# Folding the new-token bias one-hot into the decode bucket buffers, with one bias matmul per token and a later token-list load schedule

A Trainium2 kernel in raw Bass, reviewed for correctness before it was run.

## The reference

~~~python
import math
import jax, jax.numpy as jnp
from jax import lax
import numpy as np
D_MODEL = 1024
BATCH = 1
SEQ = 512
DEPTH = 1
DEC_BATCH = 8
DEC_SEQ = 4
PAST_LEN = 4096
PAGE_SIZE = 128
N_META = 16
D_CONV = D_MODEL // 2
CONV_W = 31
N_HEADS = 8
HEAD_DIM = 64
D_ATTN = N_HEADS * HEAD_DIM
IDX_HEADS = 8
IDX_DIM = 64
TOP_K_MAX = 256
N_BUCKETS = 32
MAX_EXACT = N_BUCKETS // 2
REL_MAX_DIST = 128
D_FF = 2816
FFN_CONV_W = 3
Q_BLOCK = 64
EPS = 1e-6
ATTN_SCALE = HEAD_DIM ** -0.5
IDX_SCALE = (IDX_HEADS * IDX_DIM) ** -0.5
N_IN = 2 * D_CONV + 3 * D_ATTN + IDX_HEADS * IDX_DIM + IDX_DIM + IDX_HEADS + 2 * D_MODEL
kernel_name = 'hybrid_conformer_dsa_convffn_step'
def rms_norm(x, g):
    xf = x.astype(jnp.float32)
    y = xf * lax.rsqrt(jnp.mean(xf * xf, axis=-1, keepdims=True) + EPS)
    return (y * g.astype(jnp.float32)).astype(x.dtype)
def layer_norm(x, g, b):
    xf = x.astype(jnp.float32)
    mu = jnp.mean(xf, axis=-1, keepdims=True)
    var = jnp.mean(jnp.square(xf - mu), axis=-1, keepdims=True)
    y = (xf - mu) * lax.rsqrt(var + EPS)
    return (y * g.astype(jnp.float32) + b.astype(jnp.float32)).astype(x.dtype)
def causal_dwconv(x_ext, w, b):
    c = x_ext.shape[-1]
    out = lax.conv_general_dilated(x_ext, w[:, None, :].astype(x_ext.dtype), window_strides=(1,),
                                   padding='VALID', dimension_numbers=('NWC', 'WIO', 'NWC'),
                                   feature_group_count=c)
    return out + b
def split_in(p):
    sizes = [2 * D_CONV, D_ATTN, D_ATTN, D_ATTN, IDX_HEADS * IDX_DIM, IDX_DIM, IDX_HEADS, D_MODEL, D_MODEL]
    cuts = [int(c) for c in np.cumsum(sizes)[:-1]]
    return jnp.split(p, cuts, axis=-1)
def rel_bucket(rel):
    n = jnp.maximum(rel, 0)
    nf = jnp.maximum(n, 1).astype(jnp.float32)
    large = MAX_EXACT + (jnp.log(nf / MAX_EXACT) / math.log(REL_MAX_DIST / MAX_EXACT)
                         * (N_BUCKETS - MAX_EXACT)).astype(jnp.int32)
    large = jnp.minimum(large, N_BUCKETS - 1)
    return jnp.where(n < MAX_EXACT, n, large)
def indexer_topk(q_idx, w_idx, k_idx, q_pos, n_keep):
    s = jax.nn.relu(jnp.einsum('bqhd,bld->bqhl', q_idx.astype(jnp.float32), k_idx.astype(jnp.float32)))
    score = jnp.einsum('bqhl,bqh->bql', s, w_idx.astype(jnp.float32)) * IDX_SCALE
    key_pos = jnp.arange(k_idx.shape[1])
    score = jnp.where(key_pos[None, None, :] <= q_pos[None, :, None], score, -jnp.inf)
    _, idx = lax.top_k(score, n_keep)
    return idx
def sparse_attention(q, k_sel, v_sel, key_pos, q_pos, rel_bias):
    rel = q_pos[None, :, None] - key_pos
    bias = jnp.moveaxis(rel_bias[rel_bucket(rel)], -1, 2).astype(jnp.float32)
    logits = jnp.einsum('bqhd,bqkhd->bqhk', q, k_sel).astype(jnp.float32) * ATTN_SCALE + bias
    logits = jnp.where((rel >= 0)[:, :, None, :], logits, -jnp.inf)
    p = jax.nn.softmax(logits, axis=-1).astype(v_sel.dtype)
    return jnp.einsum('bqhk,bqkhd->bqhd', p, v_sel)
def take_rows(rows, idx):
    return jax.vmap(lambda r, i: r[i])(rows, idx)
def make_prompt_attend(rel_bias):
    def attend(q, k, v, qi, ki, wi):
        b, t = q.shape[:2]
        n_keep = min(TOP_K_MAX, t // 4)
        def block(args):
            qb, qib, wib, qpos = args
            idx = indexer_topk(qib, wib, ki, qpos, n_keep)
            return sparse_attention(qb, take_rows(k, idx), take_rows(v, idx), idx, qpos, rel_bias)
        meta_out = block((q[:, :N_META], qi[:, :N_META], wi[:, :N_META], jnp.arange(N_META)))
        n_tok = t - N_META
        nb = n_tok // Q_BLOCK
        def to_blocks(a):
            return jnp.moveaxis(a[:, N_META:].reshape((b, nb, Q_BLOCK) + a.shape[2:]), 1, 0)
        qpos = (N_META + jnp.arange(n_tok)).reshape(nb, Q_BLOCK)
        outs = lax.map(block, (to_blocks(q), to_blocks(qi), to_blocks(wi), qpos))
        outs = jnp.moveaxis(outs, 0, 1).reshape(b, n_tok, N_HEADS, HEAD_DIM)
        return jnp.concatenate([meta_out, outs], axis=1)
    return attend
def make_sample_attend(cache_k, cache_v, cache_ik, page_table, rel_bias):
    def attend(q, k, v, qi, ki, wi):
        b, s = q.shape[:2]
        qpos = PAST_LEN + jnp.arange(s)
        ki_past = cache_ik[page_table].reshape(b, PAST_LEN, IDX_DIM)
        ki_all = jnp.concatenate([ki_past, ki.astype(ki_past.dtype)], axis=1)
        n_keep = min(TOP_K_MAX, (PAST_LEN + s) // 4)
        idx = indexer_topk(qi, wi, ki_all, qpos, n_keep)
        is_new = (idx >= PAST_LEN)[..., None, None]
        pi = jnp.minimum(idx, PAST_LEN - 1)
        phys = jax.vmap(lambda pt, i: pt[i // PAGE_SIZE])(page_table, pi)
        off = pi % PAGE_SIZE
        ni = jnp.clip(idx - PAST_LEN, 0, s - 1)
        k_sel = jnp.where(is_new, take_rows(k, ni), cache_k[phys, off].astype(k.dtype))
        v_sel = jnp.where(is_new, take_rows(v, ni), cache_v[phys, off].astype(v.dtype))
        return sparse_attention(q, k_sel, v_sel, idx, qpos, rel_bias)
    return attend
def trunk_layer(x, conv_past, ffn_past, attend, p):
    (g_attn, w_in, conv_w, conv_b, ln_g, ln_b, w_a_out, q_g, k_g, w_b_out, w_o,
     g_ffn, w_up, fcw, fcb, w_down) = p
    b, t, _ = x.shape
    xn = rms_norm(x, g_attn)
    a_in, q, k, v, qi, ki, wi, ga, gb = split_in(xn @ w_in)
    glu = a_in[..., :D_CONV] * jax.nn.sigmoid(a_in[..., D_CONV:])
    glu_ext = jnp.concatenate([conv_past.astype(glu.dtype), glu], axis=1)
    h = layer_norm(causal_dwconv(glu_ext, conv_w, conv_b), ln_g, ln_b)
    y_a = jax.nn.silu(h) @ w_a_out
    q = rms_norm(q.reshape(b, t, N_HEADS, HEAD_DIM), q_g)
    k = rms_norm(k.reshape(b, t, N_HEADS, HEAD_DIM), k_g)
    v = v.reshape(b, t, N_HEADS, HEAD_DIM)
    qi = qi.reshape(b, t, IDX_HEADS, IDX_DIM)
    o = attend(q, k, v, qi, ki, wi)
    y_b = o.reshape(b, t, D_ATTN) @ w_b_out
    x = x + (jax.nn.sigmoid(ga) * y_a + jax.nn.sigmoid(gb) * y_b) @ w_o
    xn2 = rms_norm(x, g_ffn)
    up = xn2 @ w_up
    a_up, b_up = up[..., :D_FF], up[..., D_FF:]
    a_ext = jnp.concatenate([ffn_past.astype(a_up.dtype), a_up], axis=1)
    a_c = causal_dwconv(a_ext, fcw, fcb)
    x = x + (jax.nn.silu(a_c) * b_up) @ w_down
    return x, k, v, ki, glu_ext[:, -(CONV_W - 1):], a_ext[:, -(FFN_CONV_W - 1):]
def setup_inputs(seed: int = 0) -> dict:
    key = jax.random.key(seed)
    ks = jax.random.split(key, 32)
    n_pages = PAST_LEN // PAGE_SIZE
    n_used = DEC_BATCH * n_pages
    n_pool = n_used + n_used // 4
    def nrm(k, shape, s):
        return jax.random.normal(k, shape, jnp.float32) * s
    return {
        'x_prompt': nrm(ks[0], (BATCH, SEQ, D_MODEL), 1.0),
        'x_sample': nrm(ks[1], (DEC_BATCH, DEC_SEQ, D_MODEL), 1.0),
        'cache_k': nrm(ks[2], (DEPTH, n_pool, PAGE_SIZE, N_HEADS, HEAD_DIM), 1.0),
        'cache_v': nrm(ks[3], (DEPTH, n_pool, PAGE_SIZE, N_HEADS, HEAD_DIM), 1.0),
        'cache_idx_k': nrm(ks[4], (DEPTH, n_pool, PAGE_SIZE, IDX_DIM), 1.0),
        'page_table': jax.random.permutation(ks[5], n_pool)[:n_used].reshape(DEC_BATCH, n_pages).astype(jnp.int32),
        'state_conv': nrm(ks[6], (DEPTH, DEC_BATCH, CONV_W - 1, D_CONV), 0.5),
        'state_ffn_conv': nrm(ks[7], (DEPTH, DEC_BATCH, FFN_CONV_W - 1, D_FF), 1.0),
        'meta_tokens': nrm(ks[8], (N_META, D_MODEL), 1.0),
        'g_attn_norm': 1.0 + nrm(ks[9], (DEPTH, D_MODEL), 0.02),
        'w_in': nrm(ks[10], (DEPTH, D_MODEL, N_IN), D_MODEL ** -0.5),
        'conv_w': nrm(ks[11], (DEPTH, CONV_W, D_CONV), CONV_W ** -0.5),
        'conv_b': nrm(ks[12], (DEPTH, D_CONV), 0.02),
        'conv_ln_g': 1.0 + nrm(ks[13], (DEPTH, D_CONV), 0.02),
        'conv_ln_b': nrm(ks[14], (DEPTH, D_CONV), 0.02),
        'w_a_out': nrm(ks[15], (DEPTH, D_CONV, D_MODEL), D_CONV ** -0.5),
        'q_norm_g': 1.0 + nrm(ks[16], (DEPTH, HEAD_DIM), 0.02),
        'k_norm_g': 1.0 + nrm(ks[17], (DEPTH, HEAD_DIM), 0.02),
        'rel_bias': nrm(ks[18], (N_BUCKETS, N_HEADS), 0.5),
        'w_b_out': nrm(ks[19], (DEPTH, D_ATTN, D_MODEL), D_ATTN ** -0.5),
        'w_o': nrm(ks[20], (DEPTH, D_MODEL, D_MODEL), D_MODEL ** -0.5),
        'g_ffn_norm': 1.0 + nrm(ks[21], (DEPTH, D_MODEL), 0.02),
        'w_up': nrm(ks[22], (DEPTH, D_MODEL, 2 * D_FF), D_MODEL ** -0.5),
        'ffn_conv_w': nrm(ks[23], (DEPTH, FFN_CONV_W, D_FF), FFN_CONV_W ** -0.5),
        'ffn_conv_b': nrm(ks[24], (DEPTH, D_FF), 0.02),
        'w_down': nrm(ks[25], (DEPTH, D_FF, D_MODEL), D_FF ** -0.5),
    }
def reference(x_prompt, x_sample, cache_k, cache_v, cache_idx_k, page_table, state_conv, state_ffn_conv,
              meta_tokens, g_attn_norm, w_in, conv_w, conv_b, conv_ln_g, conv_ln_b, w_a_out,
              q_norm_g, k_norm_g, rel_bias, w_b_out, w_o, g_ffn_norm, w_up, ffn_conv_w, ffn_conv_b, w_down):
    b = x_prompt.shape[0]
    xp = jnp.concatenate([jnp.broadcast_to(meta_tokens[None].astype(x_prompt.dtype), (b, N_META, D_MODEL)),
                          x_prompt], axis=1)
    xs = x_sample
    p_k, p_v, p_ik, p_cv, p_fc = [], [], [], [], []
    s_k, s_v, s_ik, s_cv, s_fc = [], [], [], [], []
    prompt_attend = make_prompt_attend(rel_bias)
    for l in range(DEPTH):
        params = (g_attn_norm[l], w_in[l], conv_w[l], conv_b[l], conv_ln_g[l], conv_ln_b[l], w_a_out[l],
                  q_norm_g[l], k_norm_g[l], w_b_out[l], w_o[l], g_ffn_norm[l], w_up[l],
                  ffn_conv_w[l], ffn_conv_b[l], w_down[l])
        conv0 = jnp.zeros((b, CONV_W - 1, D_CONV), xp.dtype)
        ffn0 = jnp.zeros((b, FFN_CONV_W - 1, D_FF), xp.dtype)
        xp, k1, v1, ik1, cv1, fc1 = trunk_layer(xp, conv0, ffn0, prompt_attend, params)
        p_k.append(k1); p_v.append(v1); p_ik.append(ik1); p_cv.append(cv1); p_fc.append(fc1)
        sample_attend = make_sample_attend(cache_k[l], cache_v[l], cache_idx_k[l], page_table, rel_bias)
        xs, k2, v2, ik2, cv2, fc2 = trunk_layer(xs, state_conv[l], state_ffn_conv[l], sample_attend, params)
        s_k.append(k2); s_v.append(v2); s_ik.append(ik2); s_cv.append(cv2); s_fc.append(fc2)
    y_prompt = xp[:, N_META:]
    y_sample = xs
    return (y_prompt, y_sample,
            jnp.stack(p_k), jnp.stack(p_v), jnp.stack(p_ik), jnp.stack(p_cv), jnp.stack(p_fc),
            jnp.stack(s_k), jnp.stack(s_v), jnp.stack(s_ik), jnp.stack(s_cv), jnp.stack(s_fc))
_drawn_inputs = setup_inputs
def setup_inputs(seed=0):
    import zlib
    import numpy as np
    out = dict(_drawn_inputs(seed))
    spreads = {}
    factors = {'conv_b': 4.132,
     'conv_ln_g': 6.946,
     'conv_ln_b': 8.0,
     'q_norm_g': 8.0,
     'k_norm_g': 8.15,
     'g_ffn_norm': 2.707,
     'ffn_conv_b': 5.733,
     'rel_bias': 3.137}
    for name, (base, spread) in spreads.items():
        noise = np.random.default_rng([zlib.crc32(name.encode()), seed]).standard_normal(out[name].shape)
        drawn = base * np.exp(spread * noise) if base else spread * noise
        out[name] = __import__('jax').numpy.asarray(drawn.astype(out[name].dtype))
    for name, factor in factors.items():
        out[name] = (out[name] * factor).astype(out[name].dtype)
    return out
~~~

## The kernel before

This version passed the check below.

Parts that the change does not touch are left out, as marked.

~~~python
from contextlib import ExitStack
import numpy as np
import concourse.bass as bass
from concourse import mybir
F32 = mybir.dt.float32
F32R = mybir.dt.float32r
F16 = mybir.dt.float16
I32 = mybir.dt.int32
U32 = mybir.dt.uint32
ALU = mybir.AluOpType
ACT = mybir.ActivationFunctionType
AX = mybir.AxisListType
D_MODEL, SEQ, DEC_BATCH, DEC_SEQ = 1024, 512, 8, 4
PAST_LEN, PAGE_SIZE, N_META = 4096, 128, 16
D_CONV, CONV_W, N_HEADS, HEAD_DIM = 512, 31, 8, 64
IDX_DIM, TOP_K, N_BUCKETS, REL_MAX_DIST = 64, 256, 32, 128
D_FF, FFN_CONV_W, EPS = 2816, 3, 1e-6
ATTN_SCALE = HEAD_DIM ** -0.5
IDX_SCALE = (N_HEADS * IDX_DIM) ** -0.5
NS = DEC_BATCH * DEC_SEQ
NPR = SEQ + N_META
T = NS + NPR
HALF = T // 2
P = 128
NT = -(-T // P)
ROWS = [min(P, T - P * r) for r in range(NT)]
KM = D_MODEL // P
KC = D_CONV // P
NF = D_FF // P
KEEP_PROMPT = min(TOP_K, NPR // 4)
KEEP_SAMPLE = TOP_K
BIG = 1e30
NPAGE = PAST_LEN // PAGE_SIZE
SUB = P // NPAGE
JT = PAST_LEN // P
SEGS = 4
REACH = 480
TOEP = REACH + P
EXT = CONV_W - 1
GLU = EXT + NPR
GLU_T = GLU + DEC_BATCH * (EXT + DEC_SEQ)
FEXT = FFN_CONV_W - 1
AEXT = FEXT + NPR
AEXT_T = AEXT + DEC_BATCH * (FEXT + DEC_SEQ)
COL_A, COL_G, COL_Q, COL_K, COL_V = 0, 512, 1024, 1536, 2048
COL_QI, COL_KW, COL_GA, COL_GB = 2560, 3072, 3144, 4168
KW = IDX_DIM + N_HEADS
PACK = {}
def _pack_layout():
    at = 0
    for name, width in (("ident", P), ("ones", P), ("tri", P), ("segsum", P), ("pick", NS), ("place", P), ("unplaced", 1), ("iota16", 16), ("page_of", 1),
                        ("sub_key", 1), ("sub_row", 1), ("jrow", JT), ("neg", TOEP), ("pos", TOP_K),
                        ("newmask", NS), ("own", 8 * NS), ("spread", 8 * NS), ("bucket_lo", 1), ("bucket_hi", 1), ("head_of", N_HEADS), ("token_of", 16)):
        PACK[name] = (at, at + width)
        at += width
    return at
PACK_W = _pack_layout()
def bucket_of(n):
    if n < 16:
        return max(n, 0)
    large = 16 + int(np.floor(np.log(n / 16) / np.log(REL_MAX_DIST / 16) * 16 + 1e-9))
    return min(large, N_BUCKETS - 1)
def shape_constants():
    pack = np.zeros((P, PACK_W), np.float32)
    part = np.arange(P)
    def put(name, value):
        a, b = PACK[name]
        value = np.asarray(value, np.float32)
        pack[: value.shape[0], a:b] = value
    put("ident", np.eye(P))
    put("ones", np.ones((P, P)))
    put("tri", part[:, None] < part[None, :])
    put("segsum", part[:, None] // SEGS == part[None, :] // SEGS)
    put("pick", part[:, None] == SEGS * np.arange(NS)[None, :])
    put("place", SEGS * np.arange(NS)[:, None] == part[None, :])
    put("unplaced", np.where(part % SEGS == 0, 0.0, -BIG)[:, None])
    put("iota16", np.tile(np.arange(16), (P, 1)))
    put("page_of", (part // SUB)[:, None])
    put("sub_key", ((part % SUB) * JT)[:, None])
    put("sub_row", (part % SUB)[:, None])
    put("jrow", np.tile(np.arange(JT), (P, 1)))
    put("neg", np.where(part[:, None] + REACH - np.arange(TOEP)[None, :] < 0, -BIG, 0.0))
    put("pos", np.tile(np.arange(TOP_K), (P, 1)))
    row, key = np.arange(NS)[:, None], np.arange(NS)[None, :]
    put("newmask", np.where((row // DEC_SEQ == key // DEC_SEQ) & (key <= row), 0.0, -BIG))
    own = np.zeros((NS, DEC_BATCH, N_HEADS, DEC_SEQ))
    spread = np.zeros((NS, NS, N_HEADS))
    for t in range(NS):
        own[t, t // DEC_SEQ, :, t % DEC_SEQ] = 1
        spread[t, t, :] = 1
    put("own", own.reshape(NS, -1))
    put("spread", spread.reshape(NS, -1))
    buckets = np.array([bucket_of(n) for n in range(1024)])
    lows = np.array([np.argmax(buckets == k) for k in range(N_BUCKETS)], np.float64)
    highs = np.append(lows[1:], 1e9)
    put("bucket_lo", lows[:, None])
    put("bucket_hi", highs[:, None])
    put("head_of", part[:, None] % N_HEADS == np.arange(N_HEADS)[None, :])
    put("token_of", part[:, None] // N_HEADS == np.arange(16)[None, :])
    toep = np.zeros((N_BUCKETS + 1, TOEP + P - 1), np.float32)
    for m in range(TOEP + P - 1):
        n = m - (P - 1)
        toep[bucket_of(n) if n >= 0 else N_BUCKETS, m] = 1
    new = np.zeros((N_BUCKETS, NS, NS), np.float32)
    for q in range(NS):
        for k in range(NS):
            new[bucket_of(max(q - k, 0)), q, k] = 1
    return pack, toep, new.reshape(N_BUCKETS, NS * NS)
class InOrder:
    def __init__(self, engine, own):
        self.engine, self.own, self.count = engine, own, {}
    def __call__(self, instruction, sem=None, free=False):
        sem = self.own if sem is None else sem
        if isinstance(sem, tuple):
            instruction.then_inc(sem[0], 1)
            if not free:
                self.engine.wait_ge(*sem)
            return
        instruction.then_inc(sem, 1)
        self.count[id(sem)] = self.count.get(id(sem), 0) + 1
        if not free:
            self.engine.wait_ge(sem, self.count[id(sem)])
def build(nc, IN, OUT):
    ctx = ExitStack()
    with ctx:
        build_in(nc, IN, OUT, ctx)
def build_in(nc, IN, OUT, ctx):
    def sem(name):
        return ctx.enter_context(nc.semaphore(name))
    def scratch(name, shape, dt=F32):
        return nc.dram_tensor(name, shape, dt, kind="Internal").ap()
# ... lines 132 to 137 left out
    class Place:
        def __init__(self, at, size):
            self.at, self.end = at, at + size
        def __call__(self, name, shape, dt=F32):
            n = int(np.prod(shape[1:])) * (2 if dt == F16 else 4)
            t = nc.alloc_sbuf_tensor_at(name, shape, dt, offset=self.at)
            self.at += -(-n // 32) * 32
# ... lines 145 to 147 left out
    XN = region(KM * T * 4)
    WR = region(2 * 16384)
    LONG = region(17920 + 10240 + 11232 + 33600)
    QKT, VN, IDX, ATT = LONG, LONG + 17920, LONG + 28160, LONG + 39392
    M1 = region(KM * T * 4)
    SGB = region(KM * T * 4)
    SEL = region(4 * T * 4)
    SA = region(26700)
    pack = fixed("pack", [P, PACK_W])
    cols = fixed("cols", [P, 240])
    g64 = fixed("g64", [P, 2, HEAD_DIM])
# ... lines 159 to 166 left out
    newm = fixed("newm", [NS, 3 * NS])
    relpad = fixed("relpad", [N_BUCKETS, 248])
    spare = fixed("spare", [P, 64])
    relb = fixed("relb", [N_BUCKETS + 1, N_HEADS])
    def C(name, n=P):
        a, b = PACK[name]
        return pack[0:n, a:b]
    ident, ones = C("ident"), C("ones")
    conv_col = cols[:, 0:KC * 34].rearrange("p (c k) -> p c k", k=34)
# ... lines 176 to 192 left out
    rows_conv, rows_ffn, rows_norm = q("rows_conv", [34, D_CONV]), q("rows_ffn", [4, D_FF]), q("rows_norm", [2, D_MODEL])
    toep_hot, toep_row = q("toep_hot", [N_BUCKETS + 1, TOEP + P - 1]), q("toep_row", [N_HEADS, TOEP + P - 1])
    q = Place(ATT, 33600)
    kraw = q("kraw", [P, JT * IDX_DIM])
    kselT = [q(f"kselT{i}", [P, JT // 2, P]) for i in range(2)]
    prod = q("prod", [P, JT, NS])
    qis = q("qis", [P, DEC_BATCH, 2, NS])
    wB = q("wB", [P, DEC_BATCH, N_HEADS * DEC_SEQ])
    q = Place(ATT, 33600)
    gluT = q("gluT", [P, KC, GLU_T])
    hT = q("hT", [P, KC, T])
    sig = q("sig", [P, T])
    stn = q("stn", [120, 2, 512])
    cvo = q("cvo", [120, 512])
    q = Place(ATT, 33600)
    toep = q("toep", [P, N_HEADS, TOEP])
    pr = [q(f"pr{i}", [P, T]) for i in range(2)]
    pT = q("pT", [P, NT, P])
    hotk = [q("hotk0", [N_BUCKETS, 4 * TOP_K])]
    psnew = q("psnew", [NS, P])
    q = Place(M1, KM * T * 4)
    m1 = q("m1", [P, KM, T])
    sgb = Place(SGB, KM * T * 4)("sgb", [P, KM, T])
    x2T = Place(SGB, KM * T * 4)("x2T", [P, KM, T])
    q = Place(M1, 2 * KM * T * 4)
    q = Place(SGB, KM * T * 4)
    scoreT = q("scoreT", [P, NS, JT])
    ta, tb, tc = q("ta", [P, NS * JT]), q("tb", [P, NS * JT]), q("tc", [P, NS * JT])
    sel = Place(SEL, 4 * T * 4)("sel", [P, 4, T])
    compared = Place(IDX, 11232)("compared", [P, NT - 1, T])
    TAPS_A = 16
    diag_w = [nc.alloc_sbuf_tensor_at(f"diag_w{i}", [P, TAPS_A - i, P], F32, offset=SA + 8448 + TAPS_A * P * 4 * i) for i in range(2)]
    tapped = [nc.alloc_sbuf_tensor_at(f"tapped{i}", [P, T], F32, offset=at) for i, at in enumerate((SA + 8448 + CONV_W * P * 4, IDX + (NT - 1) * T * 4))]
    HOT = P // 2
    q = Place(IDX, 11232)
    hot_a, hot_b = [q("hot_a0", [P, HOT, 16], F16)], [q("hot_b0", [P, HOT, 48], F16)]
    q = Place(SA, 26700)
    hot_a.append(q("hot_a1", [P, HOT, 16], F16))
    hot_b.append(q("hot_b1", [P, HOT, 48], F16))
    q = Place(SA, 26700)
    segS = q("segS", [P, 1024 + NS])
    junk = q("junk", [P, 1024 + NS])
    qdup = nc.alloc_sbuf_tensor_at("qdup", [NS, N_HEADS, 2, IDX_DIM], F32, offset=q.at)
    srel = [q(f"srel{i}", [P, T]) for i in range(2)]
    nat = [q(f"nat{i}", [P, 512]) for i in range(2)]
    natsq = q("natsq", [P, 512])
    kinat = q("kinat", [P, NT, IDX_DIM + KW])
    q = Place(SA, 26700)
    ksel = [q(f"ksel{i}", [P, 2, 512]) for i in range(2)]
    vsel += [q(f"vsel{i}", [P, 2, 512]) for i in range(2, 4)]
    qB = q("qB", [P, DEC_SEQ, 512])
    q = Place(XN, KM * T * 4)
    ksel += [q(f"ksel{i}", [P, 2, 512]) for i in range(2, 4)]
    lts = q("lts", [P, 288])
    negs = q("negs", [P, 288])
    psT = q("psT", [P, 2, 16, 4 * N_HEADS])
    ovm = q("ovm", [P, 512])
    lnew = q("lnew", [NS, 2 * P])
    q = Place(WR + 16384, 16384)
    tokB = [q(f"tokB{i}", [N_BUCKETS, 4 * TOP_K]) for i in range(2)]
    newhot = q("newhot", [N_BUCKETS, NS * NS])
    hotk.append(q("hotk1", [N_BUCKETS, 4 * TOP_K]))
    hi_at, lo_at = Place(XN, KM * T * 4), Place(M1, KM * T * 4)
    xnH, xnL = hi_at("xnH", [P, KM, T], F32R), lo_at("xnL", [P, KM, T], F32R)
    wraw, wlo, whi = [], [], []
    for i in range(3):
        at = LONG + 16384 * i
        wraw.append(nc.alloc_sbuf_tensor_at(f"wraw{i}", [P, 2048], F32, offset=at))
        wlo.append(nc.alloc_sbuf_tensor_at(f"wlo{i}", [P, 2048], F32R, offset=at))
        whi.append(nc.alloc_sbuf_tensor_at(f"whi{i}", [P, 2048], F32R, offset=at + 8192))
    q = Place(SEL, 4 * T * 4 + 26700)
    atail = q("atail", [P, NF, 18])
    fst = q("fst", [P, NF, 16])
    ychunk = [nc.alloc_sbuf_tensor_at(f"ychunk{i}", [P, NT, P], F32, offset=q.at + NT * P * 4 * i) for i in range(2)]
    acv = [q(f"acv{i}", [P, T]) for i in range(2)]
    aext = [q(f"aext{i}", [P, AEXT_T]) for i in range(2)]
    tile = T * 4
    spots = [WR + tile * i for i in range(32768 // tile)]
    spots += [LONG + 49152 + tile * i for i in range((72992 - 49152) // tile)]
    spots += [q.at + tile * i for i in range((q.end - q.at) // tile)]
    EARLY_HI = len(spots) - NF
# ... lines 274 to 300 left out
    G = [nc.alloc_psum_tensor(f"G{i}", [P, 2, 512], F32) for i in range(2)]
    TB = nc.alloc_psum_tensor("TB", [P, 2, 512], F32)
    UB = nc.alloc_psum_tensor("UB", [P, 2, 512], F32)
    w_in = IN["w_in"][0].rearrange("(k p) n -> p k n", p=P)
    w_up = IN["w_up"][0].rearrange("(k p) n -> p k n", p=P)
    w_dn = IN["w_down"][0].rearrange("(k p) n -> p k n", p=P)
    def ring(i, k, n):
        return wring[i % 2][:, 0:k * n].rearrange("p (k n) -> p k n", n=n)
    blocks = [(name, KM, n, [(0, n, w_in[:, :, c:c + n])]) for name, c, n in
              (("qi", COL_QI, 512), ("kw", COL_KW, KW), ("v", COL_V, 512), ("ga0", COL_GA, 512), ("q", COL_Q, 512), ("k", COL_K, 512),
               ("a", COL_A, 512), ("g", COL_G, 512), ("ga1", COL_GA + 512, 512),
               ("gb0", COL_GB, 512), ("gb1", COL_GB + 512, 512))]
    blocks.append(("ya", KC, D_MODEL, [(0, D_MODEL, IN["w_a_out"][0].rearrange("(k p) n -> p k n", p=P))]))
    blocks.append(("yb", KC, D_MODEL, [(0, D_MODEL, IN["w_b_out"][0].rearrange("(k p) n -> p k n", p=P))]))
    w_o = IN["w_o"][0].rearrange("(k p) n -> p k n", p=P)
    blocks += [(f"wo{i}", KM, 512, [(0, 512, w_o[:, :, 512 * i:512 * i + 512])]) for i in range(2)]
    HALF_F = NF // 2
# ... lines 318 to 320 left out
    for i in range(len(fblocks)):
        f_loads.append((f_loads[i - 3] if i >= 3 else 0) + 16 * len(fblocks[i][2]))
    def fview(buf, i):
        k, n, _ = fblocks[i]
# ... lines 325 to 327 left out
    DURING_PAGES = [("v", r) for r in range(NT)] + [("ga", n) for n in range(4)]
# ... lines 329 to 348 left out
    for i in range(len(blocks)):
        loads_at.append((loads_at[i - 2] if i >= 2 else 0) + 16 * len(blocks[i][3]))
    g_ready, g_freed = sem("g_ready"), [sem("g_freed0"), sem("g_freed1")]
    s_pack, s_rows, s_misc = sem("s_pack"), sem("s_rows"), sem("s_misc")
# ... lines 353 to 355 left out
    names = """cols_ready cols_done toep_ready toep_done toep_scr toep_loaded x_sq x_scaled x_trans xn_done qk_nat
# ... lines 357 to 359 left out
        st_ready st_done cvo_ready cvo_done cvo_stored ln_sq ln_mm ln_ready silu_done at_max at_prob at_trans
        at_pT at_pv at_o new_lg new_done hotk_ready hotk_used grp_lt grp_scaled grp_max grp_exp grp_prob grp_pt
        grp_ptd pv_used new_used pv_masked ov_ready ov_done at_rinv psT_clear pr_clear yb_done x2_sq x2_mm
        xn2_done fst_ready fst_done fst_loaded ua_in ua_conv ua_silu xres_loaded y_trans y_nat tail_trans
# ... lines 364 to 366 left out
    S = {n: sem(n) for n in names}
# ... lines 368 to 377 left out
    EARLY_KEYS = 8
    AT_HOT = {0: 0, 1: 1, 2: 2, 3: 3, 12: 4, 14: 5, 29: 6, 30: 7}
    AT_BIAS = {1: 0, 2: 1, 3: 2, 4: 3, 28: 4, 29: 5, 30: 6, 31: 7}
    AT_LOGITS, AT_PROBS, AT_VALUES, AT_OUT = {8: 0, 32: 1}, {9: 0, 33: 1}, {11 + i: i for i in range(16)}, {27: 0}
# ... lines 382 to 408 left out
    X_PIECES = sum(len(x_rows(r)) for r in range(NT))
    CONV_ROWS = [(GLU - EXT, GLU, ())]
# ... lines 411 to 413 left out
    GROUP = DEC_BATCH // 2
    COMPARE = 32
    SLOTS = [("q", r) for r in range(NT)] + [("k", r) for r in range(NT)]
# ... lines 417 to 441 left out
    PE_CONV, POOL_CHUNK, DVE_CHUNK = 2, 2, 3
# ... lines 443 to 454 left out
    def _(sp):
        sp.dma_start(pack[:, :], IN["c_pack"]).then_inc(s_pack, 16)
        for dst, src in ((rows_norm[0:1, :], IN["g_attn_norm"]), (rows_norm[1:2, :], IN["g_ffn_norm"]),
                         (rows_conv[0:CONV_W, :], IN["conv_w"][0]), (rows_conv[31:32, :], IN["conv_b"]),
# ... lines 459 to 462 left out
        for i in range(SUB):
            sp.dma_start(page_i[i::SUB, :], IN["page_table"].rearrange("b n -> n b"), allow_slow_non_contiguous=True).then_inc(s_misc, 16)
        for i, name in enumerate(("q_norm_g", "k_norm_g")):
            sp.dma_start(g64[:, i, :], bass.AP(IN[name].tensor, 0, [[0, P], [1, HEAD_DIM]])).then_inc(s_misc, 16)
        def lists(b):
            sp.wait_ge(S["list_ready"], 2 * (b + 1))
# ... lines 469 to 472 left out
        for i, (name, k, n, parts) in enumerate(blocks):
# ... lines 474 to 490 left out
            if name == "wo1":
# ... lines 492 to 495 left out
                ready(sp, ("yb", 0))
                sp.dma_start(fstn[:, :], IN["state_ffn_conv"][0].rearrange("b e c -> (b e) c")).then_inc(S["fst_loaded"], 16)
            if i >= 2:
                sp.wait_ge(g_ready, last_use[blocks[i - 2][0]] + 1)
# ... lines 500 to 512 left out
    def _(pe):
# ... lines 514 to 754 left out
        for stage in range(2):
# ... lines 756 to 759 left out
            for i, (a, b) in enumerate(halves()):
                for c in range(KC):
                    src = hT[:, c, a:b] if stage == 0 else gluT[:, c, a:b]
                    last = pe.matmul(UB[:, i, 0:b - a], ones, src, start=(c == 0), stop=(c == KC - 1))
            last.then_inc(S["ln_mm"], 1)
            for n in range(4 + 2 * stage, 6 + 2 * stage):
# ... lines 766 to 769 left out
        def logits(a):
# ... lines 771 to 774 left out
            for c in range(0, seen, 512):
# ... lines 776 to 778 left out
                if r:
                    pe.matmul(x, ident[:, 0:rows], sel[:, r - 1, NS + c:NS + d], start=False, stop=False)
                last = pe.matmul(x, ident[:, 0:rows], toep[:, h, TOEP - u0 - d:TOEP - u0 - c][:, ::-1], start=False, stop=True)
            last.then_inc(g_ready, 1)
        def turn_probs(a):
# ... lines 784 to 789 left out
            for k in range(r + 1):
                last = pe.transpose(UB[0:ROWS[k], 0, k * step:k * step + rows], pr[a % 2][0:rows, k * P:k * P + ROWS[k]],
                                    ident[0:rows, 0:rows])
            last.then_inc(S["at_trans"], 1)
# ... lines 794 to 800 left out
            for k in range(r + 1):
                last = pe.matmul(TB[lo:lo + 64, 0, 0:rows], vnat[0:ROWS[k], k, h * 64:(h + 1) * 64], pT[0:ROWS[k], k, 0:rows],
                                 start=(k == 0), stop=(k == r))
            last.then_inc(S["at_pv"], 1)
        pe.wait_ge(S["cvo_done"], len(CONV_ROWS))
        for h in range(N_HEADS):
            lo = 64 * (h % 2)
            last = pe.matmul(TB[0:NS, h % 2, h // 2 * NS:(h // 2 + 1) * NS], kT[lo:lo + 64, h // 2, 0:NS], qT[lo:lo + 64, h // 2, 0:NS], start=True, stop=True)
        last.then_inc(S["new_lg"], 1)
        pe.wait_ge(S["new_done"], 1)
        pe.wait_ge(S["toep_loaded"], 16)
        def bias(b):
            g, bb = b // GROUP, b % GROUP
            pe.wait_ge(S["hotk_ready"], b + 1)
            if bb == 0 and g:
                pe.wait_ge(S["pv_masked"], g)
            for qq in range(DEC_SEQ):
                i = DEC_SEQ * bb + qq
                last = pe.matmul(UB[:, 1, 0:TOP_K], relpad[:, 120 - 8 * i:248 - 8 * i], hotk[b % 2][:, qq * TOP_K:(qq + 1) * TOP_K],
                                 start=(i == 0), stop=(i == 15))
            last.then_inc(S["hotk_used"], 1)
            if bb == GROUP - 1:
                for i in range(16):
                    tt = 16 * g + i
                    pe.matmul(UB[:, 1, TOP_K:TOP_K + NS], relpad[:, 120 - 8 * i:248 - 8 * i], newhot[:, tt * NS:(tt + 1) * NS],
                              start=(i == 0), stop=(i == 15))
        def group_logits(g):
            rows = slice(g * P, (g + 1) * P)
            pe.wait_ge(S["qk_done"], 16 * (g + 1))
            if g:
                pe.wait_ge(S["ov_done"], g)
            for c in range(2):
                pe.transpose(TB[:, 1, c * P:(c + 1) * P], lgat[:, g, c, :], ident)
            pe.transpose(TB[:, 1, 256:288], lnew[:, rows], ident[0:NS, 0:NS])
            pe.matmul(TB[:, 1, 300:301], C("spread", NS)[:, rows], nold[0:NS], start=True, stop=True)
            pe.matmul(TB[:, 1, 304:336], C("spread", NS)[:, rows], newneg[:, :], start=True, stop=True).then_inc(S["grp_lt"], 1)
        def group_probs(g):
            pe.wait_ge(S["grp_prob"], g + 1)
            for c in range(2):
                pe.transpose(TB[:, 1, c * P:(c + 1) * P], lts[:, c * P:(c + 1) * P], ident)
            pe.transpose(TB[0:NS, 1, 256:384], lts[:, 256:288], ident).then_inc(S["grp_pt"], 1)
        def values_sum(i):
            g, il = i // 16, i % 16
            if il == 0:
                pe.wait_ge(S["grp_ptd"], g + 1)
                pe.matmul(UB[:, 1, :], psnew[:, :], vnat[0:NS, 0, :], start=True, stop=False, skip_group_check=True).then_inc(S["new_used"], 1)
            buf, arrived, count = value_buffer(i)
            pe.wait_ge(arrived, count)
            at = 32 * (il // 4)
            for c in range(2):
                last = pe.matmul(UB[at:at + 32, 1, :], psT[:, c, il, :], buf[:, c, :], start=False, stop=(il == 15 and c == 1), skip_group_check=True)
            last.then_inc(S["pv_used"], 1)
        def group_out(g):
            pe.wait_ge(S["pv_masked"], g + 1)
            for c in range(KC):
                last = pe.matmul(TB[:, 1, c * 16:(c + 1) * 16], ovm[:, c * P:(c + 1) * P], C("token_of"), start=True, stop=True)
            last.then_inc(S["ov_ready"], 1)
        pe.wait_ge(S["newhot_loaded"], 16)
        pe.wait_ge(S["relpad_done"], 2)
        logits(0)
        logits(1)
        for a in range(NT * N_HEADS):
            turn_probs(a)
            if a + 2 < NT * N_HEADS:
                logits(a + 2)
            weighted_sum(a)
            if a in AT_BIAS:
                bias(AT_BIAS[a])
            if a in AT_LOGITS:
                group_logits(AT_LOGITS[a])
            if a in AT_PROBS:
                group_probs(AT_PROBS[a])
            if a in AT_VALUES:
                values_sum(AT_VALUES[a])
            if a in AT_OUT:
                group_out(AT_OUT[a])
        pe.wait_ge(S["at_o"], NT * N_HEADS)
        pe.wait_ge(S["at_pT"], NT * N_HEADS)
        for i in range(1 + max(AT_VALUES.values()), NS):
            values_sum(i)
        group_out(1)
# ... lines 882 to 886 left out
        def square_sum(n):
            pe.wait_ge(S["x2_sq"], n + 1)
            for i, (a, b) in enumerate(halves()):
                last = pe.matmul(UB[:, i, 0:b - a], ones, sq560[:, a:b], start=(n == 0), stop=(n == KM - 1))
            last.then_inc(S["x2_mm"], 1)
        for n in range(KM):
            out, w = begin(("wo", n)), weights(("wo", n), KM, 512)
            for i, (a, b) in enumerate(halves()):
                for k in range(KM):
                    last = pe.matmul(out[:, i, 0:b - a], w[:, k, (n % 4) * P:(n % 4 + 1) * P], m1[:, k, a:b], start=(k == 0), stop=(k == KM - 1))
                    for r in range(NT if k == 0 else 0):
                        t0, rows = tiles(r)
                        c, d = max(t0, a), min(t0 + rows, b)
                        if c < d:
                            pe.matmul(out[:, i, c - a:d - a], xres[0:rows, r, n * P:(n + 1) * P], ident[0:rows, c - t0:d - t0],
# ... lines 902 to 933 left out
        def out_trans(n):
# ... lines 935 to 937 left out
            for r in range(NT):
                t0, rows = tiles(r)
                last = pe.transpose(UB[0:rows, r // 4, (r % 4) * P:(r % 4 + 1) * P], x2T[:, n, t0:t0 + rows], ident)
            last.then_inc(S["y_trans"], 1)
        for n in range(KM):
# ... lines 943 to 960 left out
    def _(dve):
# ... lines 962 to 1127 left out
        def prefix(src, dst, which):
            step(dve.tensor_tensor_scan(dst[:, :], src[:, :], src[:, :], 0.0, ALU.add, ALU.max))
            step(dve.tensor_tensor(scan_base, v3(dst)[:, :, 0], v3(src)[:, :, 0], ALU.subtract))
            step(dve.tensor_tensor(scan_tot, v3(dst)[:, :, JT - 1], scan_base, ALU.subtract), S["rank_ready"])
# ... lines 1132 to 1153 left out
        for x in range(2 * DEC_BATCH):
# ... lines 1155 to 1160 left out
            step(dve.tensor_tensor(other[:, :, 0:16], tci[:, part].unsqueeze(2).to_broadcast([P, HOT, 16]), iota, ALU.is_equal))
            for qq in range(2):
                keys = slice(qq * JT, (qq + 1) * JT)
                step(dve.tensor_tensor(other[:, keys, 32:48], other[:, keys, 0:16], offj.unsqueeze(2).to_broadcast([P, JT, 16]), ALU.mult),
                     S["hot_raw"] if qq else None, free=True)
            if x >= 2 and i == 1:
                take_list(dve, step, b - 1)
# ... lines 1168 to 1184 left out
        for c in range(KC):
            step(dve.scalar_tensor_tensor(halved(hT[:, c, :]), UB[:, :, 0:HALF], -1.0 / D_CONV, halved(hT[:, c, :]), ALU.mult, ALU.add), S["ln_ready"])
        dve.wait_ge(S["ln_mm"], 2)
        step(dve.tensor_scalar(halved(lnt[:, 0, :]), UB[:, :, 0:HALF], 1.0 / D_CONV, EPS, ALU.mult, ALU.add))
        rsqrt(lnt[:, 1, :], lnt[:, 0, :], lnt[:, 2, :])
        for c in range(KC):
            step(dve.tensor_tensor(hT[:, c, :], hT[:, c, :], lnt[:, 1, :], ALU.mult), S["ln_ready"])
        def at_max(a):
# ... lines 1193 to 1197 left out
            largest = mxs[0:rows, a % 2:a % 2 + 1]
            step(dve.tensor_reduce(largest, flat, AX.X, ALU.max, negate=True))
            step(dve.tensor_scalar(largest, largest, ATTN_SCALE, None, ALU.mult), S["at_max"])
        def at_prob(a):
# ... lines 1202 to 1206 left out
        def key_product(i):
            g, qq = i // 16, i % 4
            dve.wait_ge(s_ksel[i % 4], 32 * (i // 4 + 1))
            dve.wait_ge(s_qb[i % 4], 16 * (i // 4 + 1))
            x = ksel[i % 4]
            step(dve.tensor_tensor(x[:, :, :], x[:, :, :], qB[:, qq, :].unsqueeze(1).to_broadcast([P, 2, 512]), ALU.mult))
            col = (i % 16) * 8
            for c in range(2):
                last = dve.tensor_reduce(lgat[:, g, c, col:col + 8], x[:, c, :].rearrange("p (h d) -> p h d", d=64), AX.X, ALU.add)
                if c == 0:
                    step(last)
            step(last, S["qk_done"])
        for n in range(KM):
            src, free = bank(("ya", n))
            ready(dve, ("ya", n))
            freed(dve, ("ga", n))
            step(dve.tensor_tensor(halved(m1[:, n, :]), src[:, :, 0:HALF], halved(m1[:, n, :]), ALU.mult), free)
            if n < EARLY_KEYS:
                key_product(n)
        def hot_buckets(b):
            dve.wait_ge(s_tok[b % 2], 16 * (b // 2 + 1))
            if b >= 2:
                dve.wait_ge(S["hotk_used"], b - 1)
            away, hot = tokB[b % 2], hotk[b % 2]
            for qq in range(DEC_SEQ):
                x = away[:, qq * TOP_K:(qq + 1) * TOP_K]
                step(dve.tensor_scalar(x, x, -1.0, float(PAST_LEN + qq), ALU.mult, ALU.add), free=qq < 3)
            step(dve.tensor_scalar(hot[:, :], away[:, :], C("bucket_hi", N_BUCKETS), None, ALU.is_lt))
            step(dve.scalar_tensor_tensor(hot[:, :], away[:, :], C("bucket_lo", N_BUCKETS), hot[:, :], ALU.is_ge, ALU.mult), S["hotk_ready"])
        def group_max(g):
            dve.wait_ge(S["grp_scaled"], g + 1)
            step(dve.tensor_copy(nolds, TB[:, 1, 300:301]))
            step(dve.tensor_scalar(negs[:, 0:TOP_K], C("pos"), nolds, -BIG, ALU.is_ge, ALU.mult), free=True)
            step(dve.tensor_copy(negs[:, TOP_K:], TB[:, 1, 304:336]), free=True)
            step(dve.tensor_tensor(lts[:, :], UB[:, 1, 0:288], lts[:, :], ALU.add))
            step(dve.tensor_tensor(lts[:, :], lts[:, :], negs[:, :], ALU.add))
            step(dve.tensor_reduce(gmx, lts[:, :], AX.X, ALU.max, negate=True), S["grp_max"])
        def group_prob(g):
            dve.wait_ge(S["grp_exp"], g + 1)
            step(dve.reciprocal(gsum, gsum))
            step(dve.tensor_scalar(lts[:, :], lts[:, :], gsum, None, ALU.mult), S["grp_prob"])
        def group_out(g):
            dve.wait_ge(S["pv_used"], 16 * (g + 1))
            own = C("head_of").unsqueeze(2).to_broadcast([P, N_HEADS, HEAD_DIM])
            step(dve.tensor_tensor(ovm[:, :].rearrange("p (h d) -> p h d", d=HEAD_DIM), UB[:, 1, :].rearrange("p (h d) -> p h d", d=HEAD_DIM), own, ALU.mult), S["pv_masked"])
            dve.wait_ge(S["ov_ready"], g + 1)
            step(dve.tensor_copy(oT[:, :, 16 * g:16 * g + 16], TB[:, 1, 0:64].rearrange("p (c i) -> p c i", i=16)), S["ov_done"])
# ... lines 1254 to 1259 left out
        for a in range(NT * N_HEADS):
            at_prob(a)
            if a + 1 < NT * N_HEADS:
                at_max(a + 1)
            if a + EARLY_KEYS < NS:
                key_product(a + EARLY_KEYS)
            if a in AT_HOT:
                hot_buckets(AT_HOT[a])
# ... lines 1268 to 1285 left out
        dve.wait_ge(S["x2_mm"], KM)
        step(dve.tensor_scalar(halved(rstd560[:, :]), UB[:, :, 0:HALF], 1.0 / D_MODEL, EPS, ALU.mult, ALU.add))
        rsqrt(rt560[:, :], rstd560[:, :], sq560[:, :])
        for n in range(KM + 1):
# ... lines 1290 to 1299 left out
        def ffn_conv(f):
# ... lines 1301 to 1306 left out
            step(dve.tensor_scalar(y[:, NS:], x[:, 0:NPR], w[:, 0:1], w[:, 3:4], ALU.mult, ALU.add), free=True)
            step(dve.tensor_scalar(dec, ext[:, :, 0:DEC_SEQ], w[:, 0:1], w[:, 3:4], ALU.mult, ALU.add))
            for k in (1, 2):
                step(dve.scalar_tensor_tensor(y[:, NS:], x[:, k:k + NPR], w[:, k:k + 1], y[:, NS:], ALU.mult, ALU.add))
                step(dve.scalar_tensor_tensor(dec, ext[:, :, k:k + DEC_SEQ], w[:, k:k + 1], dec, ALU.mult, ALU.add),
                     S["ua_conv"] if k == 2 else None)
        def ffn_gate(f):
# ... lines 1314 to 1339 left out
    def _(act):
# ... lines 1341 to 1488 left out
        act.wait_ge(S["toep_scr"], 16)
        act.dma_start(toep[:, :, :], bass.AP(scr_toep.tensor, 0, [[1, P], [TOEP + P - 1, N_HEADS], [1, TOEP]])).then_inc(S["toep_loaded"], 16)
        act.wait_ge(S["new_lg"], 1)
        for a in range(2):
# ... lines 1493 to 1604 left out
    def _(pool):
        pool.wait_ge(S["toep_done"], 1)
        pool.dma_start(scr_toep, toep_row[:, :]).then_inc(S["toep_scr"], 16)
        idx_rows = IN["cache_idx_k"][0].rearrange("n (s j) d -> (n s) (j d)", s=SUB)
        k_rows = IN["cache_k"][0].rearrange("n t h d -> (n t) (h d)")
        v_rows = IN["cache_v"][0].rearrange("n t h d -> (n t) (h d)")
        pool.wait_ge(S["pages_done"], 1)
        pool.wait_ge(S["x_trans"], NT)
# ... lines 1613 to 1620 left out
        pool.wait_ge(S["sc_done"], 2 * DEC_BATCH)
        pool.dma_start(stn[:, :, :], IN["state_conv"][0].rearrange("(g b) e c -> (b e) g c", g=2)).then_inc(S["stn_loaded"], 16)
        pool.wait_ge(S["qk_nat"], 1)
        pool.dma_start(scr_q, nat[NT % 2][0:NS, :]).then_inc(S["q_stored"], 16)
# ... lines 1625 to 1685 left out
        def values(i):
# ... lines 1687 to 1690 left out
            gather(v_rows, value_buffer(i)[0], value_buffer(i)[1], i)
        def tokens(b):
            if b >= 2:
                pool.wait_ge(S["hotk_ready"], b - 1)
            pool.dma_start(tokB[b % 2][:, :], bass.AP(scr_tok.tensor, 4 * TOP_K * b, [[0, N_BUCKETS], [1, 4 * TOP_K]])).then_inc(s_tok[b % 2], 16)
        pool.wait_ge(S["prompt_mask"], NT - 1)
        pool.wait_ge(k_stored[0], 16 * 4)
        pool.wait_ge(k_stored[1], 16 * 2)
        pool.wait_ge(S["nat_trans"], 3 * NT)
        pool.wait_ge(s_out, 16 * 2 * (NT + 1))
        pool.wait_ge(S["list_loaded"], 16 * DEC_BATCH)
        for i in range(4):
            keys(i)
        conv_done(pool)
        for i in range(4):
            values(i)
        for i in range(4, EARLY_KEYS):
            keys(i)
        ready(pool, ("ya", KM - 1))
        pool.dma_start(newhot[:, :], IN["c_new"]).then_inc(S["newhot_loaded"], 16)
        tokens(0)
        tokens(1)
        for i in range(EARLY_KEYS, 24):
            keys(i)
            if i < EARLY_KEYS + 4:
                tokens(i - EARLY_KEYS + 2)
        for i in range(10):
            values(4 + i)
            if 24 + i < NS:
                keys(24 + i)
            if i in (4, 6):
                tokens(4 + i // 2)
        values(14)
        values(15)
        for i in range(16, 20):
            values(i)
        for i in range(20, 24):
            values(i)
        for i in range(24, NS):
            values(i)
        pool.wait_ge(S["tail_done"], 6)
        pool.dma_start(OUT["p_ffn_conv"][0, 0], tailn[0:FEXT, :]).then_inc(s_out, 16)
        pool.dma_start(OUT["s_ffn_conv"][0].rearrange("b e c -> (b e) c"), tailn[FEXT:18, :]).then_inc(s_out, 16)
        y_s = OUT["y_sample"].rearrange("b s d -> (b s) d")
# ... lines 1735 to 1747 left out
_INS = ["x_prompt", "x_sample", "cache_k", "cache_v", "cache_idx_k", "page_table", "state_conv", "state_ffn_conv",
        "meta_tokens", "g_attn_norm", "w_in", "conv_w", "conv_b", "conv_ln_g", "conv_ln_b", "w_a_out", "q_norm_g",
        "k_norm_g", "rel_bias", "w_b_out", "w_o", "g_ffn_norm", "w_up", "ffn_conv_w", "ffn_conv_b", "w_down"]
_OUTS = [("y_prompt", (1, SEQ, D_MODEL)), ("y_sample", (DEC_BATCH, DEC_SEQ, D_MODEL)),
         ("p_k", (1, 1, NPR, N_HEADS, HEAD_DIM)), ("p_v", (1, 1, NPR, N_HEADS, HEAD_DIM)), ("p_idx_k", (1, 1, NPR, IDX_DIM)),
         ("p_conv", (1, 1, EXT, D_CONV)), ("p_ffn_conv", (1, 1, FEXT, D_FF)),
         ("s_k", (1, DEC_BATCH, DEC_SEQ, N_HEADS, HEAD_DIM)), ("s_v", (1, DEC_BATCH, DEC_SEQ, N_HEADS, HEAD_DIM)),
         ("s_idx_k", (1, DEC_BATCH, DEC_SEQ, IDX_DIM)), ("s_conv", (1, DEC_BATCH, EXT, D_CONV)),
         ("s_ffn_conv", (1, DEC_BATCH, FEXT, D_FF))]
def kernel(**inputs):
# ... lines 1758 to 1763 left out
    given = {n: _np.ascontiguousarray(inputs[n]) for n in _INS}
    given["c_pack"], given["c_toep"], given["c_new"] = shape_constants()
    for name, a in given.items():
        arrays[f"in_{name}_dram"] = a
        ins[name] = nc.dram_tensor(f"in_{name}_dram", a.shape, _mybir.dt.from_np(a.dtype), kind="ExternalInput").ap()
    for name, shape in _OUTS:
        outs[name] = nc.dram_tensor(f"out_{name}_dram", shape, F32, kind="ExternalOutput").ap()
# ... lines 1771 to 1774 left out
~~~

## The change

The relative-position one-hot for the four new keys depends only on the query's position in its decode step. The 32-by-32 table therefore shrinks to 4 by 32 and sits behind the 256 selected-key columns of each bucket buffer. One 288-column matmul per token then yields the bias for old and new keys together, removing 16 small matmuls per group and the separate `newhot` buffer. The `tokens` loads for batches 2 to 5 move three key gathers later on the Pool queue, so the gathers go first.

~~~diff
--- before.py
+++ after.py
@@ -100,13 +100,13 @@
     toep = np.zeros((N_BUCKETS + 1, TOEP + P - 1), np.float32)
     for m in range(TOEP + P - 1):
         n = m - (P - 1)
         toep[bucket_of(n) if n >= 0 else N_BUCKETS, m] = 1
-    new = np.zeros((N_BUCKETS, NS, NS), np.float32)
-    for q in range(NS):
+    new = np.zeros((N_BUCKETS, DEC_SEQ, NS), np.float32)
+    for q in range(DEC_SEQ):
         for k in range(NS):
-            new[bucket_of(max(q - k, 0)), q, k] = 1
-    return pack, toep, new.reshape(N_BUCKETS, NS * NS)
+            new[bucket_of(max(q - k % DEC_SEQ, 0)), q, k] = 1
+    return pack, toep, new
 class InOrder:
     def __init__(self, engine, own):
         self.engine, self.own, self.count = engine, own, {}
     def __call__(self, instruction, sem=None, free=False):
@@ -207,9 +207,9 @@
     q = Place(ATT, 33600)
     toep = q("toep", [P, N_HEADS, TOEP])
     pr = [q(f"pr{i}", [P, T]) for i in range(2)]
     pT = q("pT", [P, NT, P])
-    hotk = [q("hotk0", [N_BUCKETS, 4 * TOP_K])]
+    hotk = [q("hotk0", [N_BUCKETS, DEC_SEQ, TOP_K + NS])]
     psnew = q("psnew", [NS, P])
     q = Place(M1, KM * T * 4)
     m1 = q("m1", [P, KM, T])
     sgb = Place(SGB, KM * T * 4)("sgb", [P, KM, T])
@@ -249,10 +249,9 @@
     ovm = q("ovm", [P, 512])
     lnew = q("lnew", [NS, 2 * P])
     q = Place(WR + 16384, 16384)
     tokB = [q(f"tokB{i}", [N_BUCKETS, 4 * TOP_K]) for i in range(2)]
-    newhot = q("newhot", [N_BUCKETS, NS * NS])
-    hotk.append(q("hotk1", [N_BUCKETS, 4 * TOP_K]))
+    hotk.append(q("hotk1", [N_BUCKETS, DEC_SEQ, TOP_K + NS]))
     hi_at, lo_at = Place(XN, KM * T * 4), Place(M1, KM * T * 4)
     xnH, xnL = hi_at("xnH", [P, KM, T], F32R), lo_at("xnL", [P, KM, T], F32R)
     wraw, wlo, whi = [], [], []
     for i in range(3):
@@ -815,16 +814,11 @@
             if bb == 0 and g:
                 pe.wait_ge(S["pv_masked"], g)
             for qq in range(DEC_SEQ):
                 i = DEC_SEQ * bb + qq
-                last = pe.matmul(UB[:, 1, 0:TOP_K], relpad[:, 120 - 8 * i:248 - 8 * i], hotk[b % 2][:, qq * TOP_K:(qq + 1) * TOP_K],
+                last = pe.matmul(UB[:, 1, 0:TOP_K + NS], relpad[:, 120 - 8 * i:248 - 8 * i], hotk[b % 2][:, qq, :],
                                  start=(i == 0), stop=(i == 15))
             last.then_inc(S["hotk_used"], 1)
-            if bb == GROUP - 1:
-                for i in range(16):
-                    tt = 16 * g + i
-                    pe.matmul(UB[:, 1, TOP_K:TOP_K + NS], relpad[:, 120 - 8 * i:248 - 8 * i], newhot[:, tt * NS:(tt + 1) * NS],
-                              start=(i == 0), stop=(i == 15))
         def group_logits(g):
             rows = slice(g * P, (g + 1) * P)
             pe.wait_ge(S["qk_done"], 16 * (g + 1))
             if g:
@@ -854,9 +848,9 @@
             pe.wait_ge(S["pv_masked"], g + 1)
             for c in range(KC):
                 last = pe.matmul(TB[:, 1, c * 16:(c + 1) * 16], ovm[:, c * P:(c + 1) * P], C("token_of"), start=True, stop=True)
             last.then_inc(S["ov_ready"], 1)
-        pe.wait_ge(S["newhot_loaded"], 16)
+        pe.wait_ge(S["newhot_loaded"], 32)
         pe.wait_ge(S["relpad_done"], 2)
         logits(0)
         logits(1)
         for a in range(NT * N_HEADS):
@@ -1226,14 +1220,14 @@
         def hot_buckets(b):
             dve.wait_ge(s_tok[b % 2], 16 * (b // 2 + 1))
             if b >= 2:
                 dve.wait_ge(S["hotk_used"], b - 1)
-            away, hot = tokB[b % 2], hotk[b % 2]
+            away, hot = tokB[b % 2][:, :].rearrange("p (q k) -> p q k", q=DEC_SEQ), hotk[b % 2][:, :, 0:TOP_K]
             for qq in range(DEC_SEQ):
-                x = away[:, qq * TOP_K:(qq + 1) * TOP_K]
+                x = away[:, qq, :]
                 step(dve.tensor_scalar(x, x, -1.0, float(PAST_LEN + qq), ALU.mult, ALU.add), free=qq < 3)
-            step(dve.tensor_scalar(hot[:, :], away[:, :], C("bucket_hi", N_BUCKETS), None, ALU.is_lt))
-            step(dve.scalar_tensor_tensor(hot[:, :], away[:, :], C("bucket_lo", N_BUCKETS), hot[:, :], ALU.is_ge, ALU.mult), S["hotk_ready"])
+            step(dve.tensor_scalar(hot, away, C("bucket_hi", N_BUCKETS), None, ALU.is_lt))
+            step(dve.scalar_tensor_tensor(hot, away, C("bucket_lo", N_BUCKETS), hot, ALU.is_ge, ALU.mult), S["hotk_ready"])
         def group_max(g):
             dve.wait_ge(S["grp_scaled"], g + 1)
             step(dve.tensor_copy(nolds, TB[:, 1, 300:301]))
             step(dve.tensor_scalar(negs[:, 0:TOP_K], C("pos"), nolds, -BIG, ALU.is_ge, ALU.mult), free=True)
@@ -1706,15 +1700,16 @@
             values(i)
         for i in range(4, EARLY_KEYS):
             keys(i)
         ready(pool, ("ya", KM - 1))
-        pool.dma_start(newhot[:, :], IN["c_new"]).then_inc(S["newhot_loaded"], 16)
+        for i in range(2):
+            pool.dma_start(hotk[i][:, :, TOP_K:], IN["c_new"]).then_inc(S["newhot_loaded"], 16)
         tokens(0)
         tokens(1)
         for i in range(EARLY_KEYS, 24):
             keys(i)
-            if i < EARLY_KEYS + 4:
-                tokens(i - EARLY_KEYS + 2)
+            if EARLY_KEYS + 3 <= i < EARLY_KEYS + 7:
+                tokens(i - EARLY_KEYS - 1)
         for i in range(10):
             values(4 + i)
             if 24 + i < NS:
                 keys(24 + i)
~~~

## The check

The check is the build for the chip, then a run in the instruction-level simulator with its race detector on. The run must end, and the outputs must be finite and agree with the reference within bounds. The ways it can end:

A. it passes
B. a data race: two accesses to the same memory (SBUF, PSUM or DRAM) that nothing orders, a PSUM bank conflict among them
C. a semaphore race: a wait that different increments can meet, or an increment or clear that is not ordered with a wait and can change what the wait sees
D. deadlock or hang: instructions wait on each other for ever, whether the build finds the cycle, the simulator stops, or the run times out
E. NaN or inf turns up in an output or on the way
F. wrong values: finite, but they differ from the reference by more than the check allows
G. a read of memory that was never written or still holds another tile's data, or an access out of bounds
H. the build refuses the kernel: no space, an operand or instruction that the hardware rules do not allow, or a check of the builder such as low-precision accumulation
I. the chip stops the program with an error

## The review, before the run

**Meaning of the smaller table.** Token `i = DEC_SEQ * bb + qq` has query position `qq`. For keys of its own batch, `q - k` equals `qq - k % DEC_SEQ`. Keys of other batches get a finite bias and are then masked by `newmask` through `newneg`. The values are unchanged.

**Shapes and rules.**
- `hotk[b % 2][:, qq, :]` is [32, 288], so the output `UB[:, 1, 0:288]` fits one 512-column fp32 bank.
- `hotk[i][:, :, TOP_K:]` and `c_new` are both [32, 4, 32], contiguous in the last dimension.
- The DVE views of `tokB` and `hotk` are both [32, 4, 256].

**PSUM.** A group's 16 matmuls start at `i == 0` and stop at `i == 15`, all on the same 288 columns. The visible probability transposes use `UB[..., 0, ...]`, and `values_sum` takes bank 1 only after `group_probs`. `pv_masked` guards group 1's restart. The PSUM page says a starting matmul clears the bank's written bits; there is now one start per group instead of two.

**Space.** In ATT, `toep` takes 19456 bytes, `pr` 4480, `pT` 2560, `hotk0` 4608 and `psnew` 512. The total is 31616 of 33600. In the upper half of WR, 8192 + 4608 = 12800 of 16384.

**Semaphores.** Two loads add 16 each, and PE waits for 32 on `newhot_loaded`. `hotk_used` still rises once per batch, on the last read of the buffer. DVE rewrites only columns 0:256, so the constant columns survive all four uses. Adjacent DVE and DMA writes touch disjoint bytes.

**Deadlock.** `tokens(2..5)` now follow `keys(11..14)`.
- `keys(11)` should need only `key_product(7)`, which runs in the `ya` loop.
- `tokens(3)` needs `hot_buckets(1)`, which needs key 9.
- `tokens(4)` needs `hot_buckets(2)`, which needs `tokens(2)`, key 10 and `bias(0)`.
- `tokens(5)` needs `hot_buckets(3)`, which needs `tokens(3)`, key 11 and `bias(1)`.

Each prerequisite is issued earlier. No cycle appears.

**Prior occupants of the new DMA target.** `newhot` used to sit wholly in the upper WR half, whose last occupant was the `ya` weights. `ready(pool, ("ya", KM - 1))` was therefore the right guard, and it still is for `hotk[1]`.

`hotk[0]` lies in ATT at bytes 26496 to 31104. The four constant slices fall at 27520, 28672, 29824 and 30976, each 128 bytes long, on partitions 0 to 31.
- The first slice overlays `stn` (24480 to 28576). PE read that for the convolution before `ya`, so it is ordered.
- The last slice overlays the old `wB` (30720 to 31744). Pool waited for `sc_done` long before.
- The middle two overlay `cvo` (28576 to 30624). This is the staging tile for the convolution-state output, and a DMA reads it under `cvo_stored`.

Before the change, the first writer of that part of `hotk[0]` was DVE in `hot_buckets(0)`, inside the attention loop. A wait on the last `cvo` store could sit just before that loop, or in ACT before the `toep` load, and still protect it.

The Pool DMA now writes there right after `ya`. The visible Pool waits are `toep_done`, `pages_done`, `x_trans`, `sc_done`, `qk_nat`, `prompt_mask`, `k_stored`, `nat_trans`, `s_out`, `list_loaded`, `conv_done` and `ya`. None names `cvo_stored`. In the printed lines, PE itself waits even for `cvo_done` only after the `ya` section, so `ya` does not visibly carry the store's completion. The DMA page adds that DMAs are ordered only by a completion semaphore, not by sharing a queue or by elapsed time.

Unless an unseen engine waits for the last `cvo` store before `ya`, the constant load is an unordered write against a DMA read. The data would probably be right in time, yet the race detector would object. This place deserves the least trust: `pool.dma_start(hotk[i][:, :, TOP_K:], IN["c_new"])` with `i == 0`.

**Chances.** A 0.43, B 0.46, C 0.01, D 0.03, E 0.01, F 0.02, G 0.02, H 0.02, I 0.00.

Forecast: B

## The result

The version failed with a data race.

~~~text
RaceCondition: Single-core race (core 0)
WRITE(hotk0_101) without proper synchronization with prior op READ(cvo_96) that updates cvo_stored to 128, but this WRITE only waited on cvo_stored >= 112. Both are SDMA packets (numbered per (queue, engine) ring, over the whole run, in the order their producers registered them): prior is packets on HWDGE queue of Activation (qActDynamicHW) engines 0,1,2,3,4,5,6,7,8,9,10,11,12,13,14 (#14 on engine 0); current is packets on SWDGE queue 0 (qPoolDynamic) engines 0,1,2,3,4,5,6,7,8,9,10,11,12,13,14,15 (#53 on engine 0): different DMA queues, and nothing but a waited semaphore orders packets across  [cut]
Prior Instruction I-11163 : ACT DMACopy wait:S[cvo_done]>=4 out=[dt.float32@out_s_conv_dram_set+92160:[[512, 30], [1, 512]]] in=[dt.float32@cvo_96_set+2048:[[512, 30], [1, 512]]] queue=qActDynamicHW mode=Copy oob_is_err=True cce_op=AluOpType.bypass single_packet=False ant_dge_precooked=True  update:S[cvo_stored]+=16
Current Instruction I-12483 :  PL DMACopy wait:S[g_ready]>=59 out=[dt.float32@hotk0_101_set+256:[[1152, 32], [288, 4], [1, 32]]] in=[dt.float32@in_c_new_dram_set:[[32, 128], [1, 1], [1, 32]]] queue=qPoolDynamic mode=Copy oob_is_err=True cce_op=AluOpType.bypass single_packet=False ant_dge_precooked=False  update:S[newhot_loaded]+=16
~~~

## The repair

A later version passed the same check. Against the failing version:

~~~diff
--- before.py
+++ after.py
@@ -1695,18 +1695,19 @@
         pool.wait_ge(S["list_loaded"], 16 * DEC_BATCH)
         for i in range(4):
             keys(i)
         conv_done(pool)
         for i in range(4):
             values(i)
         for i in range(4, EARLY_KEYS):
             keys(i)
         ready(pool, ("ya", KM - 1))
+        pool.wait_ge(S["cvo_stored"], 16 * (1 + DEC_BATCH))
         for i in range(2):
             pool.dma_start(hotk[i][:, :, TOP_K:], IN["c_new"]).then_inc(S["newhot_loaded"], 16)
         tokens(0)
         tokens(1)
         for i in range(EARLY_KEYS, 24):
             keys(i)
             if EARLY_KEYS + 3 <= i < EARLY_KEYS + 7:
                 tokens(i - EARLY_KEYS - 1)
         for i in range(10):
~~~

## Why

**What the change moved.** The constant one-hot used to be loaded into `newhot`, which lay in the upper half of WR. Its last occupant there was the `ya` weights, so `ready(pool, ("ya", KM - 1))` was a sufficient guard. The change sends the same DRAM input into the bucket buffers:

`pool.dma_start(hotk[i][:, :, TOP_K:], IN["c_new"])`

The guard stayed the same. For `i == 0` the destination is now in the ATT region, which has different earlier occupants.

**The overlap.** In ATT, `toep` (19456 bytes), `pr` (4480) and `pT` (2560) place `hotk0` at byte 26496. Its four constant slices are 128 bytes each and start at 27520, 28672, 29824 and 30976. In the other layout of ATT, `gluT` (13280), `hT` (8960), `sig` (2240) and `stn` (4096) place `cvo` at 28576 to 30624. The second and third slices therefore lie on `cvo`. The message shows this write as `hotk0_101_set+256:[[1152, 32], [288, 4], [1, 32]]`: offset 256 is `TOP_K`, on partitions 0 to 31.

**The missing edge.** `cvo` is the staging tile for the convolution-state outputs, and its reader is a DMA issued by ACT. The prior instruction writes `s_conv` from offset 92160. One batch is 30 × 512 = 15360 elements, so this is batch 6. With one prompt store and batches 0 to 5 ahead of it, it is the eighth store, and 8 × 16 = 128, the value in the message. It reads 30 partitions of `cvo` from element 2048, which is partition 4. Partitions 4 to 31 are thus shared with the Pool write.

Pool's write is known to follow only `cvo_stored >= 112`, which is seven stores. That knowledge reached Pool through other waits, because the write's own wait is `S[g_ready]>=59`. A likely source is a wait for seven stores before `cvo` was refilled for its last piece (`cvo_done` 4), but those lines are not printed.

The eighth store and Pool's load are on different DMA queues, with no waited semaphore between them. Hence the race.

**Why the earlier version passed.** In that version DVE was the first writer of the bytes that `hotk0` shares with `cvo`, in `hot_buckets`, inside the attention loop. The passing run means that write was ordered after the stores. Which wait ordered it is not shown.

**The repair.** One line does all the work:

`pool.wait_ge(S["cvo_stored"], 16 * (1 + DEC_BATCH))`

It stands before the loads and waits for 144, which is one prompt store plus eight sample stores. This cures the fault, because the load is not issued until every store out of `cvo` has completed.

Waiting for the total is also right. The Trainium skill's page "DMA: Bandwidth & Descriptors" warns that two DMAs in flight on one semaphore can fill each other's counts. A wait for 128 could then pass on increments of the ninth store while the eighth is still reading.

The line is needed only for `i == 0`; `hotk[1]` stays in WR behind the `ya` guard. The repair leaves the table, the bias matmul, the DVE views and the later `tokens` calls as they were, so they had no part in the failure.

**Not settled.** The checker reports one pair. Whether the ninth store also overlaps partitions 0 to 31 is not shown.

## On a chip

It could do harm on a chip: the skill page "DMA: Bandwidth & Descriptors" says that only a completion semaphore orders one DMA after another, so the one-hot load could land in `cvo` while batch 6's state is still being read, and zeros and ones would then go out in `s_conv`. How often that would happen depends on how long before the load the store finishes, and no timing is shown.

## The review in hindsight

The forecast was B, and the review named the load and the staging tile of the pair the tool reported. The deciding step was to lay out both uses of ATT in bytes and ask who last used the new DMA target: "The middle two overlay `cvo` (28576 to 30624)." It then listed the visible Pool waits and found that "None names `cvo_stored`", and it singled out the `i == 0` load as the place of least trust.

It also explained why the old guard sufficed for `newhot` but not for `hotk[0]`, and why a wait that protected the DVE write need not protect an earlier Pool write.

Two small points remain. "PE itself waits even for `cvo_done` only after the `ya` section" can be worked out for the printed wait: PE's later wait on `newhot_loaded` needs Pool to have passed `ready(pool, ("ya", KM - 1))`, and no `ya` matmul stands between the two PE waits. The conclusion did not need it, since `cvo_done` is not a store's completion. The review also spoke of the last store, whereas the reported pair has the eighth of nine. The lines that issue the stores are not printed, so this could not be read off before the run, and a wait for the full count, 144, covers both.

## What to carry to other kernels

When a load is moved to another buffer, list again what last occupied the new bytes; the old guard was chosen for the old address. Count an outgoing DMA as a reader of its staging tile until its semaphore has reached the full count. When a buffer gains an earlier writer, the wait that protected its first write before may now come too late.
